# Splitting the 31-tap depthwise convolution on the Vector engine into two alternating running sums, with relaxed self-waits and a re-cut tap schedule

A Trainium2 kernel in raw Bass, reviewed for correctness before it was run.

## The reference

~~~python
import jax, jax.numpy as jnp
from jax import lax
import numpy as np
D_MODEL = 2048
BATCH = 1
SEQ = 512
DEPTH = 1
D_CONV = D_MODEL // 2
CONV_WIDTH = 31
D_POOL = D_MODEL // 2
POOL_WINDOWS = (2, 4, 8, 16)
N_POOL_GROUPS = len(POOL_WINDOWS)
POOL_GROUP_DIM = D_POOL // N_POOL_GROUPS
N_BRANCHES = 2
D_IN_PROJ = 2 * D_CONV + D_POOL + N_BRANCHES * D_MODEL
D_FF = 5632
FFN_CONV_WIDTH = 3
PLE_DIM = 256
EPS = 1e-6
kernel_name = "hybrid_conformer_pool_gated_block"
def rmsnorm(x, g):
    xf = x.astype(jnp.float32)
    y = xf * lax.rsqrt(jnp.mean(xf * xf, axis=-1, keepdims=True) + EPS) * g.astype(jnp.float32)
    return y.astype(x.dtype)
def layernorm(x, g, b):
    xf = x.astype(jnp.float32)
    mu = jnp.mean(xf, axis=-1, keepdims=True)
    var = jnp.mean(jnp.square(xf - mu), axis=-1, keepdims=True)
    y = (xf - mu) * lax.rsqrt(var + EPS) * g.astype(jnp.float32) + b.astype(jnp.float32)
    return y.astype(x.dtype)
def causal_depthwise_conv(u, w, b):
    k, c = w.shape
    y = lax.conv_general_dilated(
        u, w[:, None, :].astype(u.dtype),
        window_strides=(1,), padding=[(k - 1, 0)],
        dimension_numbers=("NWC", "WIO", "NWC"),
        feature_group_count=c)
    return y + b.astype(u.dtype)
def causal_pool_minus_self(u, window):
    uf = u.astype(jnp.float32)
    seq = uf.shape[1]
    cs = jnp.cumsum(uf, axis=1)
    shifted = jnp.pad(cs[:, :-window], ((0, 0), (window, 0), (0, 0)))
    count = jnp.minimum(jnp.arange(seq, dtype=jnp.float32) + 1.0, float(window))
    mean = (cs - shifted) / count[None, :, None]
    return (mean - uf).astype(u.dtype)
def setup_inputs(seed: int = 0) -> dict:
    key = jax.random.key(seed)
    ks = jax.random.split(key, 32)
    nrm = lambda k, shape, scale: jax.random.normal(k, shape, jnp.float32) * scale
    gain = lambda k, n: 1.0 + 0.01 * jax.random.normal(k, (n,), jnp.float32)
    return {
        "x": nrm(ks[0], (BATCH, SEQ, D_MODEL), 1.0),
        "p": nrm(ks[1], (DEPTH, BATCH, SEQ, PLE_DIM), 1.0),
        "mix_pre_g": gain(ks[2], D_MODEL),
        "w_in": nrm(ks[3], (D_MODEL, D_IN_PROJ), D_MODEL ** -0.5),
        "conv_a_w": nrm(ks[4], (CONV_WIDTH, D_CONV), CONV_WIDTH ** -0.5),
        "conv_a_b": nrm(ks[5], (D_CONV,), 0.01),
        "ln_a_g": gain(ks[6], D_CONV),
        "ln_a_b": nrm(ks[7], (D_CONV,), 0.01),
        "w_a_out": nrm(ks[8], (D_CONV, D_MODEL), D_CONV ** -0.5),
        "pool_w": nrm(ks[9], (N_POOL_GROUPS, POOL_GROUP_DIM, POOL_GROUP_DIM), POOL_GROUP_DIM ** -0.5),
        "pool_scale": 1.0 + 0.1 * jax.random.normal(ks[10], (D_POOL,), jnp.float32),
        "w_b_out": nrm(ks[11], (D_POOL, D_MODEL), D_POOL ** -0.5),
        "w_o": nrm(ks[12], (D_MODEL, D_MODEL), D_MODEL ** -0.5),
        "mix_post_g": gain(ks[13], D_MODEL),
        "ffn_pre_g": gain(ks[14], D_MODEL),
        "w_up": nrm(ks[15], (D_MODEL, 2 * D_FF), D_MODEL ** -0.5),
        "conv_f_w": nrm(ks[16], (FFN_CONV_WIDTH, 2 * D_FF), FFN_CONV_WIDTH ** -0.5),
        "conv_f_b": nrm(ks[17], (2 * D_FF,), 0.01),
        "w_down": nrm(ks[18], (D_FF, D_MODEL), D_FF ** -0.5),
        "ffn_post_g": gain(ks[19], D_MODEL),
        "w_ple": nrm(ks[20], (PLE_DIM, D_MODEL), PLE_DIM ** -0.5),
        "w_ple_gate": nrm(ks[21], (D_MODEL, D_MODEL), D_MODEL ** -0.5),
        "ple_post_g": gain(ks[22], D_MODEL),
    }
def reference(x, p, mix_pre_g, w_in, conv_a_w, conv_a_b, ln_a_g, ln_a_b, w_a_out,
              pool_w, pool_scale, w_b_out, w_o, mix_post_g, ffn_pre_g, w_up,
              conv_f_w, conv_f_b, w_down, ffn_post_g, w_ple, w_ple_gate, ple_post_g):
    bsz, seq, _ = x.shape
    for i in range(DEPTH):
        h = rmsnorm(x, mix_pre_g)
        proj = h @ w_in
        a_in, b_in, gates = jnp.split(proj, [2 * D_CONV, 2 * D_CONV + D_POOL], axis=-1)
        a_val, a_gate = jnp.split(a_in, 2, axis=-1)
        a = a_val * jax.nn.sigmoid(a_gate)
        a = causal_depthwise_conv(a, conv_a_w, conv_a_b)
        a = jax.nn.silu(layernorm(a, ln_a_g, ln_a_b))
        y_a = a @ w_a_out
        b_groups = b_in.reshape(bsz, seq, N_POOL_GROUPS, POOL_GROUP_DIM)
        pooled = jnp.stack(
            [causal_pool_minus_self(b_groups[:, :, g], w) for g, w in enumerate(POOL_WINDOWS)],
            axis=2)
        mixed = jnp.einsum("bsgc,gcd->bsgd", pooled, pool_w).reshape(bsz, seq, D_POOL)
        y_b = (mixed * pool_scale) @ w_b_out
        g_a, g_b = jnp.split(jax.nn.sigmoid(gates), N_BRANCHES, axis=-1)
        merged = g_a * y_a + g_b * y_b
        x = x + rmsnorm(merged @ w_o, mix_post_g)
        h2 = rmsnorm(x, ffn_pre_g)
        up = causal_depthwise_conv(h2 @ w_up, conv_f_w, conv_f_b)
        u_gate, u_val = jnp.split(up, 2, axis=-1)
        f = (jax.nn.gelu(u_gate, approximate=True) * u_val) @ w_down
        x = x + rmsnorm(f, ffn_post_g)
        e = (p[i] @ w_ple) * jax.nn.sigmoid(x @ w_ple_gate)
        x = x + rmsnorm(e, ple_post_g)
    return x
_drawn_inputs = setup_inputs
def setup_inputs(seed=0):
    import zlib
    import numpy as np
    out = dict(_drawn_inputs(seed))
    spreads = {}
    factors = {'mix_pre_g': 6.708,
     'conv_a_b': 23.226,
     'ln_a_g': 46.657,
     'ln_a_b': 49.544,
     'mix_post_g': 30.668,
     'ffn_pre_g': 36.441,
     'conv_f_b': 37.076,
     'ffn_post_g': 173.955,
     'ple_post_g': 200.0}
    for name, (base, spread) in spreads.items():
        noise = np.random.default_rng([zlib.crc32(name.encode()), seed]).standard_normal(out[name].shape)
        drawn = base * np.exp(spread * noise) if base else spread * noise
        out[name] = __import__('jax').numpy.asarray(drawn.astype(out[name].dtype))
    for name, factor in factors.items():
        out[name] = (out[name] * factor).astype(out[name].dtype)
    return out
~~~

## The kernel before

This version passed the check below.

Parts that the change does not touch are left out, as marked.

~~~python
from contextlib import ExitStack
import numpy as np
import concourse.bass as bass
from concourse import mybir
F32 = mybir.dt.float32
F32R = mybir.dt.float32r
ALU = mybir.AluOpType
ACT = mybir.ActivationFunctionType
P = 128
TOK = 512
BLK = TOK // P
D = 2048
DC = D // P
H = D // 2
HC = H // P
FF = 5632
FC = FF // P
CONV_W = 31
PAD = CONV_W - 1
WINDOWS = (2, 4, 8, 16)
PGD = H // len(WINDOWS)
PPAD = 16
FTAPS = 3
PLE = 256
PLEC = PLE // P
EPS = 1e-6
GRP = 4
NGRP = FC // GRP
UNIT = 8 * P
RAW, SLOTS, BANKS = 2, 4, 4
U_A = 0
U_B = U_A + 4 * HC
U_P = U_B + 2 * HC
U_M1 = U_P + 2
U_M2 = U_M1 + 3 * DC
U_O = U_M2 + 3 * DC
U_F = U_O + 2 * DC
U_L = U_F + 4 * FC + 8 * NGRP
U_G = U_L + 4
U_END = U_G + 2 * DC
T_A = DC
T_B = T_A + 2 * HC
T_P = T_B + HC
T_M1 = T_P + HC
T_M2 = T_M1 + 2 * DC
T_O = T_M2 + 2 * DC
T_F = T_O + DC
T_G = T_F + 2 * FC + DC * NGRP
Q_LN, Q_O, Q_X2, Q_F, Q_E = 0, HC, HC + DC, HC + 2 * DC, HC + 3 * DC
S_LN, S_X2, S_F, S_E = 0, HC, HC + DC, HC + 2 * DC
G_A, G_M1, G_M2, G_G = 0, HC, HC + DC, HC + 2 * DC
C_MIXPRE, C_MIXPOST, C_FFNPRE, C_FFNPOST, C_PLEPOST = 0, DC, 2 * DC, 3 * DC, 4 * DC
C_CAB = 5 * DC
C_LNG = C_CAB + HC
C_LNB = C_LNG + HC
C_PSC = C_LNB + HC
C_CAW = C_PSC + HC
C_CFB = C_CAW + CONV_W * HC
C_CFW = C_CFB + 2 * FC
C_ALL = C_CFW + FTAPS * 2 * FC
class At:
    def __init__(self, c, i=None, k=0):
        self.c, self.i, self.k = c, i, k
    def __add__(self, n):
        return At(self.c + n, self.i, self.k)
    def value(self):
        return self.c if self.i is None or self.k == 0 else self.i * self.k + self.c
    def slot(self, n):
        assert self.k % n == 0
        return self.c % n
    def raw_count(self):
        assert self.k % RAW == 0
        return At(16 * (self.c // RAW + 1), self.i, 16 * self.k // RAW)
class Tally:
    def __init__(self, eng, sem):
        self.eng, self.sem, self.at = eng, sem, At(0)
    def __call__(self, ins):
        ins.then_inc(self.sem, 1)
        self.at = self.at + 1
    def settle(self):
        self.eng.wait_ge(self.sem, self.at.value())
    def enter(self, i, per):
        self.base, self.at = self.at.c, At(self.at.c, i, per)
    def leave(self, n, per):
        assert self.at.c - self.base == per, f"the loop adds {self.at.c - self.base}, not {per}"
        self.at = At(self.base + n * per)
def build(nc, x, p, mix_pre_g, w_in, conv_a_w, conv_a_b, ln_a_g, ln_a_b, w_a_out, pool_w, pool_scale, w_b_out,
          w_o, mix_post_g, ffn_pre_g, w_up, conv_f_w, conv_f_b, w_down, ffn_post_g, w_ple, w_ple_gate,
          ple_post_g, out):
    xt_dram = nc.dram_tensor("xt_dram", (P, DC, TOK), F32, kind="Internal").ap()
    x2_dram = nc.dram_tensor("x2_dram", (P, DC, TOK), F32, kind="Internal").ap()
    ctx = ExitStack()
    with ctx:
        sem = lambda name: ctx.enter_context(nc.semaphore(name))
        cursor = [16512]
        def region(nbytes):
            at = cursor[0]
            cursor[0] += (nbytes + 63) // 64 * 64
            return at
        def place(name, shape, dt, offset):
            return nc.alloc_sbuf_tensor_at(name, shape, dt, offset=offset)
        FULL = DC * TOK * 4
        r_raw, r_whi, r_wlo = region(RAW * UNIT * 4), region(SLOTS * UNIT * 4), region(SLOTS * UNIT * 4)
        r1, r2, r3, r4 = region(FULL), region(FULL), region(FULL), region(FULL)
        r5 = region(HC * (PAD + TOK) * 4)
        w_raw = place("w_raw", [P, RAW, UNIT], F32, r_raw)
        w_hi = place("w_hi", [P, SLOTS, UNIT], F32R, r_whi)
        w_lo = place("w_lo", [P, SLOTS, UNIT], F32R, r_wlo)
        xg_hi = place("xg_hi", [P, DC, TOK], F32R, r1)
        xg_lo = place("xg_lo", [P, DC, TOK], F32R, r2)
        x2_back = place("x2_back", [P, DC, TOK], F32, r1)
        x3_hi = place("x3_hi", [P, DC, TOK], F32R, r2)
        y_nat = place("y_nat", [P, 2, BLK, TOK], F32, r2)
        xt = place("xt", [P, DC, TOK], F32, r3)
        pooled_hi = place("pooled_hi", [P, HC, TOK], F32R, r3)
        pooled_lo = place("pooled_lo", [P, HC, TOK], F32R, r3 + FULL // 2)
        merged = place("merged", [P, DC, TOK], F32, r3)
        x2 = place("x2", [P, DC, TOK], F32, r3)
        f_acc = place("f_acc", [P, DC, TOK], F32, r3)
        x3_lo = place("x3_lo", [P, DC, TOK], F32R, r3)
        x_nat = place("x_nat", [P, BLK, D], F32, r4)
        mixed_hi = place("mixed_hi", [P, HC, TOK], F32R, r4)
        mixed_lo = place("mixed_lo", [P, HC, TOK], F32R, r4 + FULL // 2)
        a_hi = place("a_hi", [P, HC, TOK], F32R, r4)
        a_lo = place("a_lo", [P, HC, TOK], F32R, r4 + FULL // 2)
        og = place("og", [P, DC, TOK], F32, r4)
# ... lines 127 to 133 left out
        pool_f = place("pool_f", [P, TOK], F32, r_pool + 12 * (PPAD + TOK))
        a_conv = place("a_conv", [P, HC, PAD + TOK], F32, r5)
        up_gate = place("up_gate", [P, 2 + TOK], F32, r5)
        up_val = place("up_val", [P, 2 + TOK], F32, r5 + 2112)
# ... lines 138 to 144 left out
        small = lambda name, shape: place(name, shape, F32, region(4 * int(np.prod(shape[1:]))))
        par = small("par", [P, C_ALL])
        ident = small("ident", [P, P])
        ones = small("ones", [P, P])
        diag = small("diag", [P, BLK, P])
        r_bc = small("r_bc", [P, TOK])
        sq = small("sq", [P, 2, TOK])
        acc = small("acc", [P, TOK])
        scaled = small("scaled", [P, TOK])
        sig = small("sig", [P, TOK])
        tmp = small("tmp", [P, TOK])
        conv_acc = small("conv_acc", [P, TOK])
        x_sums = small("x_sums", [P, 2 * BLK])
        x_sum = small("x_sum", [P, BLK])
# ... lines 159 to 163 left out
        ps = ctx.enter_context(nc.psum_tensor("ps", [P, 8, TOK], F32))
# ... lines 165 to 192 left out
        F_UP = lambda j: U_F if j == 0 else U_F + 4 * GRP + 24 * (j - 1)
        F_DOWN = lambda j: U_F + 4 * GRP + 24 * j + (4 * GRP if j < NGRP - 1 else 0)
        FT_UP = lambda j: T_F if j == 0 else T_F + 2 * GRP + 24 * (j - 1)
        FT_DOWN = lambda j: T_F + 2 * GRP + 24 * j + (2 * GRP if j < NGRP - 1 else 0)
        @block.sync
        def _(sp):
# ... lines 199 to 201 left out
            def load(u, src, width=P):
                if not (u.i is None and u.c < RAW):
                    sp.wait_ge(lo_ready, (u + (1 - RAW)).value())
                    sp.sem_inc(slots_freed, 1)
                s = u.slot(RAW)
                sp.dma_start(w_raw[:, s].rearrange("p (k n) -> p k n", n=width), src).then_inc(raw_in[s], 16)
            def column(u, w, col, halves=2):
                for h in range(halves):
                    load(u + h, w[:, 8 * h:8 * h + 8, bass.ds(col, P)])
            for h in range(2):
                for b in range(BLK):
# ... lines 213 to 229 left out
            def down(u, row, v):
                load(u, wdn[:, row:row + GRP, bass.ds(v, 2 * P)] if isinstance(row, int) else wdn[:, bass.ds(row, GRP), v:v + 2 * P], 2 * P)
            with sp.Fori(0, GRP) as c:
                column(At(F_UP(0), c, 4), wup, c * P)
# ... lines 234 to 279 left out
        def _(pe):
            pe.wait_ge(consts_ready, 2)
            def bank_free(t):
                if not (t.i is None and t.c < BANKS):
                    pe.wait_ge(tiles_taken, (t + (1 - BANKS)).value())
            def products(o, s, cols, hi, lo, start, stop):
                pe.matmul(o, w_hi[:, s, cols], hi, start=start, stop=False)
                pe.matmul(o, w_hi[:, s, cols], lo, start=False, stop=False)
                return pe.matmul(o, w_lo[:, s, cols], hi, start=False, stop=stop)
            def tile(u, t, hi, lo, chunks=DC, arrives=None):
                bank_free(t)
                for k in range(chunks):
                    if k % 8 == 0:
                        pe.wait_ge(lo_ready, (u + (k // 8 + 1)).value())
                    if arrives is not None:
                        pe.wait_ge(arrives, k + 1)
                    last = products(ps[:, t.slot(BANKS)], (u + k // 8).slot(SLOTS), slice(k % 8 * P, (k % 8 + 1) * P),
# ... lines 297 to 319 left out
            pe.wait_ge(par_ready, 1)
            n = CONV_W * HC // 2
            for j in range(2):
                pe.transpose(ps[:, B_PAR, C_CAW + j * n:C_CAW + (j + 1) * n], par_nat[0:n, 1 + j], ident[0:n, 0:n])
# ... lines 324 to 328 left out
            with pe.Fori(0, HC // 2) as i:
                for j in range(4):
                    tile(At(U_A + 2 * j, i, 8), At(T_A + j, i, 4), xg_hi, xg_lo, arrives=xg_ready if j == 0 else None)
            with pe.Fori(0, 2) as i:
                for j in range(4):
                    tile(At(U_B + 2 * j, i, 8), At(T_B + j, i, 4), xg_hi, xg_lo)
            for n in range(2):
                u = At(U_P + n)
                pe.wait_ge(lo_ready, (u + 1).value())
                for j in range(4):
                    g, mo = 2 * n + j // 2, j % 2
# ... lines 340 to 364 left out
            spread(3)
            def up(u, t, c, arrives=None):
                for j in range(2):
                    tile(u + (4 * c + 2 * j), t + (2 * c + j), xg_hi, xg_lo, arrives=arrives if j == 0 else None)
# ... lines 369 to 371 left out
            def down(u, t, half):
                for v in range(DC // 2):
                    pe.wait_ge(lo_ready, (u + (v + 1)).value())
                    for j in range(2):
                        bank_free(t + (2 * v + j))
# ... lines 377 to 383 left out
            with pe.Fori(0, (NGRP - 1) // 2) as i:
                for s in range(2):
                    for c in range(GRP):
                        up(At(F_UP(1 + s), i, 48), At(FT_UP(1 + s), i, 48), c)
                    pe.wait_ge(g_ready, At(GRP * (1 + s), i, 2 * GRP).value())
                    down(At(F_DOWN(s), i, 48), At(FT_DOWN(s), i, 48), s)
            pe.wait_ge(g_ready, FC)
# ... lines 391 to 427 left out
        def _(act):
            f = act.activation
            def split(u):
                act.wait_ge(raw_in[u.slot(RAW)], u.raw_count().value())
                f(w_hi[:, u.slot(SLOTS)], w_raw[:, u.slot(RAW)], ACT.Copy).then_inc(hi_ready, 1)
            def step(u, ahead=True):
                act.wait_ge(units_done, (u + 1).value())
                if ahead:
                    split(u + SLOTS)
            def standard_deviation(n, total, src):
                f(std[:], src, ACT.Sqrt, bias=eps[:], scale=1.0 / total).then_inc(std_ready, 1)
            for j, (v, n) in enumerate(((mix_pre_g, DC), (mix_post_g, DC), (ffn_pre_g, DC), (ffn_post_g, DC), (ple_post_g, DC),
                                        (conv_a_b, HC), (ln_a_g, HC), (ln_a_b, HC), (pool_scale, HC))):
                row = j * DC if j < 5 else C_CAB + (j - 5) * HC
                act.dma_start(par_nat[row:row + n, 0], v.rearrange("(c p) -> c p", p=P)).then_inc(par_in0, 16)
            taps = conv_a_w.rearrange("k (c p) -> (k c) p", p=P)
            n = CONV_W * HC // 2
            for j in range(2):
                act.dma_start(par_nat[0:n, 1 + j], taps[j * n:(j + 1) * n]).then_inc(par_in1, 16)
            act.dma_start(par_nat[0:2 * FC, 3], conv_f_b.rearrange("(c p) -> c p", p=P)).then_inc(par_in1, 16)
            for k in range(FTAPS):
                act.dma_start(par_nat[0:2 * FC, 4 + k], conv_f_w[k].rearrange("(c p) -> c p", p=P)).then_inc(par_in1, 16)
            act.wait_ge(par_ready, 1)
            for h in range(2):
                act.wait_ge(x_in[h], 16 * BLK)
                for b in range(BLK):
                    if h + b > 0:
                        act.wait_ge(x_squares, h * BLK + b)
                    f(sq[:].rearrange("p a t -> p (a t)"), x_nat[:, b, h * H:(h + 1) * H], ACT.Square,
                      accum_out=x_sums[:, h * BLK + b:h * BLK + b + 1]).then_inc(x_squares, 1)
                    for c in (2 * (h * BLK + b), 2 * (h * BLK + b) + 1):
                        act.wait_ge(x_turned, c + 1)
                        f(xg_hi[:, c], ps[:, c % BANKS], ACT.Identity, scale=par[:, C_MIXPRE + c:C_MIXPRE + c + 1]).then_inc(xg_hi_ready, 1)
                    if h == 1:
                        split(At(b))
# ... lines 463 to 465 left out
            def sigmoid(t):
                act.wait_ge(tiles_taken, (t + 1).value())
                f(sig[:], scaled[:], ACT.Sigmoid).then_inc(sigmoid_ready, 1)
            with act.Fori(0, HC // 2) as i:
# ... lines 470 to 481 left out
            for n in range(2):
                step(At(U_P + n))
                for j in range(4):
                    c = 4 * n + j
                    f(mixed_hi[:, c], ps[:, (T_P + c) % BANKS], ACT.Identity, scale=par[:, C_PSC + c:C_PSC + c + 1]).then_inc(mixed_hi_ready, 1)
            with act.Fori(0, 3 * DC // 16) as i:
                for j in range(4):
# ... lines 489 to 493 left out
            for j in range(4):
                u = At(U_M1 + 9 * DC // 4 + 3 * j)
                step(u)
                for c in (2 * j, 2 * j + 1):
                    act.wait_ge(centred, c + 1)
                    if c >= 2:
                        act.wait_ge(squares_added, c - 1)
                    f(sq[:, c % 2], a_conv[:, c, PAD:], ACT.Square).then_inc(squares_ready, 1)
                step(u + 1)
                sigmoid(At(T_M1 + 3 * DC // 2 + 2 * j))
# ... lines 504 to 506 left out
            for c in range(HC):
                act.wait_ge(ln_scaled, c + 1)
                if c > 0:
                    act.wait_ge(a_ready, c)
                f(tmp[:], scaled[:] if c % 2 == 0 else conv_acc[:], ACT.Silu, bias=par[:, C_LNB + c:C_LNB + c + 1]).then_inc(silu_ready, 1)
                act.wait_ge(silu_ready, c + 1)
                f(a_hi[:, c], tmp[:], ACT.Copy).then_inc(a_hi_ready, 1)
# ... lines 514 to 523 left out
            with act.Fori(0, DC // 4) as i:
                for j in range(4):
                    u = At(U_O + 2 * j, i, 8)
                    step(u)
                    step(u + 1)
                    act.wait_ge(tiles_taken, At(T_O + j - 1, i, 4).value())
                    f(og[:, bass.ds(i * 4 + j, 1)], ps[:, j:j + 1], ACT.Identity, scale=par[:, bass.ds(i * 4 + (C_MIXPOST + j), 1)])
                    f(sq[:, j % 2], ps[:, j], ACT.Square).then_inc(squares_ready, 1)
            act.wait_ge(sums_done, 2)
            standard_deviation(3, D, ps[:, B_SUM, 0:BLK])
            for c in range(DC):
                act.wait_ge(x2_ready, c + 1)
                f(xg_hi[:, c], x2[:, c], ACT.Identity, scale=par[:, C_FFNPRE + c:C_FFNPRE + c + 1]).then_inc(x2g_hi_ready, 1)
                if c >= 2:
                    act.wait_ge(squares_added, S_X2 + c - 1)
                f(sq[:, c % 2], x2[:, c], ACT.Square).then_inc(squares_ready, 1)
            def param(base, q):
                return par[:, q.c + base:q.c + base + 1] if q.i is None else par[:, bass.ds(q.i * q.k + (q.c + base), 1)]
            def up(u, t, q, half, first=False):
                def high(c):
                    act.wait_ge(ff_ready, (q + (c + 1)).value())
                    f(g_hi[:, half, c], ff_prod[:], ACT.Copy).then_inc(g_hi_ready, 1)
                def first_tap(dst, src, c, j):
                    act.wait_ge(tiles_taken, (t + (2 * c + j + 1)).value())
                    f(dst[:], src[:, 0:TOK], ACT.Identity, scale=param(C_CFW + j * FC, q + c),
                      bias=param(C_CFB + j * FC, q + c)).then_inc(first_tap_ready, 1)
                for c in range(GRP):
# ... lines 551 to 558 left out
                    step(u + (4 * c + 2))
                    act.wait_ge(gate_conv_ready, (q + (c + 1)).value())
                    f(gelu_g[:], gate_c[:], ACT.Gelu_apprx_tanh).then_inc(gelu_ready, 1)
                    step(u + (4 * c + 3))
# ... lines 563 to 573 left out
            for v in range(DC // 2):
                step(At(F_DOWN(NGRP - 1) + v))
                for j in range(2):
                    m = 2 * v + j
                    act.wait_ge(tiles_taken, FT_DOWN(NGRP - 1) + m + 1)
                    if m >= 2:
                        act.wait_ge(squares_added, S_F + m - 1)
                    f(sq[:, m % 2], f_acc[:, m], ACT.Square).then_inc(squares_ready, 1)
            for n in range(4):
                step(At(U_L + n))
# ... lines 584 to 591 left out
            def gate(u, t, m, j, ahead=True):
                step(u, ahead)
                step(u + 1, ahead)
                f(sig[:], ps[:, j], ACT.Sigmoid).then_inc(sigmoid_ready, 1)
                act.wait_ge(tiles_taken, (t + 1).value())
                act.wait_ge(squares_added, (m + (S_E + j - 1)).value())
                src = e_buf[:, bass.ds(m.i * m.k + (m.c + j), 1)] if m.i is not None else e_buf[:, m.c + j:m.c + j + 1]
                f(sq[:, j % 2], src, ACT.Square).then_inc(squares_ready, 1)
            with act.Fori(0, DC // 4 - 1) as i:
                for j in range(4):
# ... lines 602 to 613 left out
        def _(dve):
# ... lines 615 to 617 left out
            def split(u):
                dve.wait_ge(hi_ready, (u + 1).value())
                s = u.slot(SLOTS)
                dve.tensor_tensor(w_lo[:, s], w_raw[:, u.slot(RAW)], as_f32(w_hi[:, s]), ALU.subtract).then_inc(lo_ready, 1)
            def step(u):
                split(u + SLOTS)
            def scale_tile(dst, t):
                dve.tensor_tensor(dst, ps[:, t.slot(BANKS)], r_bc[:], ALU.mult).then_inc(tiles_taken, 1)
            def factor(n, dst=r_bc):
                dve.wait_ge(std_ready, n)
                op(dve.reciprocal(rstd[:], std[:]))
                op.settle()
                for b in range(BLK):
                    ins = dve.tensor_scalar(diag[:, b], ident[:], rstd[:, b:b + 1], None, ALU.mult)
                ins.then_inc(diag_ready, 1)
                dve.wait_ge(spread_done, n if n == 1 else n + 1)
                op(dve.tensor_copy(dst[:], ps[:, B_BC]))
                op.settle()
            def clear_acc():
                op(dve.memset(acc[:], 0.0))
                op.settle()
            def low(dst, src, hi, done):
                dve.tensor_tensor(dst, src, as_f32(hi), ALU.subtract).then_inc(done, 1)
            def scaled_low(dst, src, scale, hi, done):
                dve.scalar_tensor_tensor(out=dst, in0=src, scalar=scale, in1=as_f32(hi), op0=ALU.mult, op1=ALU.subtract).then_inc(done, 1)
            def normed(dst, src, g):
                op(dve.scalar_tensor_tensor(out=dst, in0=src, scalar=g, in1=r_bc[:], op0=ALU.mult, op1=ALU.mult))
            def add_squares(slot, made, added):
                dve.wait_ge(squares_ready, made)
                if not isinstance(added, int) or added > 0:
                    dve.wait_ge(squares_added, added)
                dve.tensor_tensor(acc[:], acc[:], sq[:, slot], ALU.add).then_inc(squares_added, 1)
            dve.wait_ge(par_turned, 1)
            dve.tensor_copy(par[:, 0:C_CAW], ps[:, B_PAR, 0:C_CAW]).then_inc(par_ready, 1)
            dve.wait_ge(par_ready, 1)
            for c in range(DC):
                dve.wait_ge(xg_hi_ready, c + 1)
                scaled_low(xg_lo[:, c], ps[:, c % BANKS], par[:, C_MIXPRE + c:C_MIXPRE + c + 1], xg_hi[:, c], xg_ready)
                dve.tensor_copy(xt[:, c], ps[:, c % BANKS]).then_inc(tiles_taken, 1)
                if c >= HC and c % 2 == 1:
                    split(At((c - HC) // 2))
            dve.wait_ge(x_squares, 2 * BLK)
            dve.tensor_tensor(x_sum[:], x_sums[:, 0:BLK], x_sums[:, BLK:2 * BLK], ALU.add).then_inc(x_sums_ready, 1)
            dve.wait_ge(par_turned, 2)
            op(dve.tensor_copy(par[:, C_CAW:C_CFB], ps[:, B_PAR, C_CAW:C_CFB]))
            op(dve.tensor_copy(par[:, C_CFB:C_ALL], ps[:, B_PAR2, 0:C_ALL - C_CFB]))
            dve.wait_ge(consts_ready, 3 + PPAD)
            factor(1)
            op(dve.memset(a_conv[:, :, 0:PAD], 0.0))
            clear_acc()
            def conv_taps(c, first, last):
                chunk = lambda k: flat(a_conv[:, bass.ds(c, 1), k:k + TOK])
                for k in range(first, last):
                    weight = par[:, bass.ds(c + (C_CAW + k * HC), 1)]
                    op.settle()
                    if k == 0:
                        op(dve.tensor_scalar(conv_acc[:], chunk(0), weight, par[:, bass.ds(c + C_CAB, 1)], ALU.mult, ALU.add))
                    else:
                        dst = chunk(PAD) if k == CONV_W - 1 else conv_acc[:]
                        op(dve.scalar_tensor_tensor(out=dst, in0=chunk(k), scalar=weight, in1=conv_acc[:], op0=ALU.mult, op1=ALU.add))
                if last == CONV_W:
                    op.settle()
                    op(dve.tensor_tensor(acc[:], acc[:], chunk(PAD), ALU.add))
            per = 2 + CONV_W + 1
            with dve.Fori(0, HC // 2) as i:
                op.enter(i, per)
                for j in range(2):
                    u, t = At(U_A + 4 * j, i, 8), At(T_A + 2 * j, i, 4)
                    taps = ((5, 11), (11, 17), (17, 24), (24, CONV_W)) if j == 1 else ((0, 0), (0, 0), (0, 0), (0, 5))
                    step(u)
                    conv_taps(i, *taps[0])
                    step(u + 1)
                    scale_tile(scaled[:], t)
                    conv_taps(i, *taps[1])
                    step(u + 2)
                    conv_taps(i, *taps[2])
                    step(u + 3)
                    scale_tile(tmp[:], t + 1)
                    dve.wait_ge(tiles_taken, (t + 2).value())
                    dve.wait_ge(sigmoid_ready, At(G_A + j + 1, i, 2).value())
                    op(dve.tensor_tensor(flat(a_conv[:, bass.ds(i * 2 + j, 1), PAD:]), tmp[:], sig[:], ALU.mult))
                    conv_taps(i, *taps[3])
            op.leave(HC // 2, per)
            def gated(dst, t, sigmoids, done):
                dve.wait_ge(sigmoid_ready, sigmoids.value())
                dve.tensor_tensor(dst, ps[:, t.slot(BANKS)], sig[:], ALU.mult).then_inc(done, 1)
            op(dve.memset(u_pool[:, 0:PPAD], 0.0))
            dve.wait_ge(xt_out, 16)
            def pooled_low(c):
                dve.wait_ge(pooled_hi_ready, c + 1)
                low(pooled_lo[:, c], pool_f[:], pooled_hi[:, c], pooled_ready)
            for c in range(HC):
                w = WINDOWS[c // 2]
                step(At(U_B + 2 * c))
                if c > 0:
                    pooled_low(c - 1)
                conv_taps(HC // 2, 4 * c, min(4 * c + 4, CONV_W))
                step(At(U_B + 2 * c + 1))
                scale_tile(u_pool[:, PPAD:], At(T_B + c))
                dve.wait_ge(tiles_taken, T_B + c + 1)
                have, s = 1, u_pool
                while have < w:
                    dst = s_pool[:, have.bit_length() % 2]
                    op.settle()
                    op(dve.tensor_tensor(dst[:, 2 * have - 1:], s[:, 2 * have - 1:], s[:, have - 1:PPAD + TOK - have], ALU.add))
                    s, have = dst, 2 * have
                op.settle()
                op(dve.tensor_tensor(pool_f[:, 0:w - 1], s[:, PPAD:PPAD + w - 1], inv_count[:, 0:w - 1], ALU.mult))
                op.settle()
                op(dve.tensor_tensor(pool_f[:, 0:w - 1], pool_f[:, 0:w - 1], u_pool[:, PPAD:PPAD + w - 1], ALU.subtract))
                dve.scalar_tensor_tensor(out=pool_f[:, w - 1:], in0=s[:, PPAD + w - 1:], scalar=1.0 / w,
                                         in1=u_pool[:, PPAD + w - 1:], op0=ALU.mult, op1=ALU.subtract).then_inc(pool_f_ready, 1)
                dve.wait_ge(pool_f_ready, c + 1)
            pooled_low(HC - 1)
            for n in range(2):
                step(At(U_P + n))
                for j in range(4):
                    c = 4 * n + j
                    dve.wait_ge(mixed_hi_ready, c + 1)
                    scaled_low(mixed_lo[:, c], ps[:, (T_P + c) % BANKS], par[:, C_PSC + c:C_PSC + c + 1], mixed_hi[:, c], tiles_taken)
            per = CONV_W + 1
            with dve.Fori(0, 3 * DC // 16) as i:
                op.enter(i, per)
                for j in range(4):
                    c = i + (HC // 2 + 1)
                    taps = ((8 * j, 8 * j + 3), (8 * j + 3, 8 * j + 5), (8 * j + 5, min(8 * j + 8, CONV_W)))
                    u, t = At(U_M1 + 3 * j, i, 12), At(T_M1 + 2 * j, i, 8)
                    step(u)
                    conv_taps(c, *taps[0])
                    step(u + 1)
                    scale_tile(scaled[:], t)
                    conv_taps(c, *taps[1])
                    step(u + 2)
                    gated(flat(merged[:, bass.ds(i * 4 + j, 1)]), t + 1, At(G_M1 + j + 1, i, 4), tiles_taken)
                    conv_taps(c, *taps[2])
            op.leave(3 * DC // 16, per)
            op.settle()
            dve.tensor_scalar(acc[:], acc[:], 1.0 / H, None, ALU.mult).then_inc(mean_sum_ready, 1)
            dve.wait_ge(spread_done, 2)
            op(dve.tensor_copy(tmp[:], ps[:, B_BC]))
            clear_acc()
            for j in range(4):
                u, t = At(U_M1 + 9 * DC // 4 + 3 * j), At(T_M1 + 3 * DC // 2 + 2 * j)
                step(u)
                for c in (2 * j, 2 * j + 1):
                    dve.tensor_tensor(a_conv[:, c, PAD:], a_conv[:, c, PAD:], tmp[:], ALU.subtract).then_inc(centred, 1)
                step(u + 1)
                scale_tile(scaled[:], t)
                for c in (2 * j, 2 * j + 1):
                    add_squares(c % 2, Q_LN + c + 1, S_LN + c)
                step(u + 2)
                gated(merged[:, 3 * DC // 4 + j], t + 1, At(G_M1 + 3 * DC // 4 + j + 1), tiles_taken)
            factor(2, dst=acc)
            n_buf = (scaled, conv_acc)
            for c in range(HC):
                if c >= 2:
                    dve.wait_ge(silu_ready, c - 1)
                dve.scalar_tensor_tensor(out=n_buf[c % 2][:], in0=a_conv[:, c, PAD:], scalar=par[:, C_LNG + c:C_LNG + c + 1],
                                         in1=acc[:], op0=ALU.mult, op1=ALU.mult).then_inc(ln_scaled, 1)
                if c > 0:
                    dve.wait_ge(a_hi_ready, c)
                    low(a_lo[:, c - 1], tmp[:], a_hi[:, c - 1], a_ready)
            dve.wait_ge(a_hi_ready, HC)
            low(a_lo[:, HC - 1], tmp[:], a_hi[:, HC - 1], a_ready)
            with dve.Fori(0, DC // 4) as i:
                for j in range(4):
# ... lines 784 to 788 left out
                    gated(tmp[:], t + 1, At(G_M2 + j + 1, i, 4), tiles_taken)
                    dve.wait_ge(tiles_taken, (t + 2).value())
                    m = flat(merged[:, bass.ds(i * 4 + j, 1)])
                    dve.tensor_tensor(m, m, tmp[:], ALU.add).then_inc(merged_ready, 1)
            clear_acc()
            for c in range(DC):
                dve.wait_ge(merged_hi_ready, c + 1)
                low(xg_lo[:, c], merged[:, c], xg_hi[:, c], merged_split)
            with dve.Fori(0, DC // 4) as i:
                for j in range(4):
                    u, t = At(U_O + 2 * j, i, 8), At(T_O + j, i, 4)
                    step(u)
                    step(u + 1)
                    dve.wait_ge(squares_ready, At(Q_O + j + 1, i, 4).value())
                    dve.wait_ge(tiles_taken, t.value())
                    dve.tensor_tensor(acc[:], acc[:], sq[:, j % 2], ALU.add).then_inc(tiles_taken, 1)
            factor(3)
            clear_acc()
            dve.wait_ge(xt_in, 16)
            t_buf = (scaled, conv_acc)
            def x2_tail(c):
                dve.wait_ge(x2g_hi_ready, c + 1)
                scaled_low(xg_lo[:, c], x2[:, c], par[:, C_FFNPRE + c:C_FFNPRE + c + 1], xg_hi[:, c], x2g_ready)
                add_squares(c % 2, Q_X2 + c + 1, S_X2 + c)
            for c in range(DC):
                op(dve.tensor_tensor(t_buf[c % 2][:], og[:, c], r_bc[:], ALU.mult))
                op.settle()
                dve.tensor_tensor(x2[:, c], xt[:, c], t_buf[c % 2][:], ALU.add).then_inc(x2_ready, 1)
                if c > 0:
                    x2_tail(c - 1)
# ... lines 819 to 821 left out
            def param(base, q):
                return par[:, q.c + base:q.c + base + 1] if q.i is None else par[:, bass.ds(q.i * q.k + (q.c + base), 1)]
            def up(u, t, q, half, first=False):
                def last_taps(dst, src, c, j, tally):
                    dve.wait_ge(first_tap_ready, At(2 * (q.c + c) + j + 1, q.i, 2 * q.k).value())
                    dve.wait_ge(tiles_taken, (t + (2 * c + j + 1)).value())
                    op(dve.scalar_tensor_tensor(out=dst[:], in0=src[:, 1:1 + TOK], scalar=param(C_CFW + 2 * FC + j * FC, q + c),
                                                in1=dst[:], op0=ALU.mult, op1=ALU.add))
                    op.settle()
                    tally(dve.scalar_tensor_tensor(out=dst[:], in0=src[:, 2:2 + TOK], scalar=param(C_CFW + 4 * FC + j * FC, q + c),
                                                   in1=dst[:], op0=ALU.mult, op1=ALU.add))
                def product(c):
                    last_taps(val_c, up_val, c, 1, op)
                    op.settle()
                    dve.wait_ge(gelu_ready, (q + (c + 1)).value())
                    dve.tensor_tensor(ff_prod[:], gelu_g[:], val_c[:], ALU.mult).then_inc(ff_ready, 1)
                def product_low(c):
                    dve.wait_ge(g_hi_ready, (q + (c + 1)).value())
                    low(g_lo[:, half, c], ff_prod[:], g_hi[:, half, c], g_ready)
                for c in range(GRP):
# ... lines 842 to 856 left out
            def down(u, t, last=False):
                for v in range(DC // 2):
                    step(u + v)
                    for j in range(2):
                        m = 2 * v + j
                        dve.tensor_tensor(f_acc[:, m], f_acc[:, m], ps[:, (t + m).slot(BANKS)], ALU.add).then_inc(tiles_taken, 1)
                        if last and m > 0:
                            add_squares((m - 1) % 2, Q_F + m, S_F + m - 1)
# ... lines 865 to 867 left out
            dve.wait_ge(f_zero, 1)
            per = 2 * GRP * 3
            with dve.Fori(0, (NGRP - 1) // 2) as i:
                op.enter(i, per)
                for s in range(2):
                    up(At(F_UP(1 + s), i, 48), At(FT_UP(1 + s), i, 48), At(GRP * (1 + s), i, 2 * GRP), 1 - s)
                    down(At(F_DOWN(s), i, 48), At(FT_DOWN(s), i, 48))
            op.leave((NGRP - 1) // 2, per)
            for k in range(PLEC):
                dve.wait_ge(p_hi_ready, k + 1)
# ... lines 878 to 883 left out
            for n in range(4):
# ... lines 885 to 889 left out
                for c in range(4 * n, 4 * n + 4):
                    normed(t_buf[c % 2][:], f_acc[:, c], par[:, C_FFNPOST + c:C_FFNPOST + c + 1])
                    op.settle()
                    dve.tensor_tensor(x2_back[:, c], x2_back[:, c], t_buf[c % 2][:], ALU.add).then_inc(x3_ready, 1)
                    if c > 0:
                        x3_low(c - 1)
            x3_low(DC - 1)
            def gate(u, t, m, j, ahead=True):
# ... lines 898 to 900 left out
                n = m + j
                e = flat(e_buf[:, bass.ds(m.i * m.k + n.c, 1)]) if m.i is not None else e_buf[:, n.c]
                dve.wait_ge(sigmoid_ready, (n + (G_G + 1)).value())
                dve.tensor_tensor(e, e, sig[:], ALU.mult).then_inc(tiles_taken, 1)
                add_squares(j % 2, (n + (Q_E + 1)).value(), (n + S_E).value())
            with dve.Fori(0, DC // 4 - 1) as i:
                for j in range(4):
# ... lines 908 to 911 left out
            for c in range(DC):
                normed(t_buf[c % 2][:], e_buf[:, c], par[:, C_PLEPOST + c:C_PLEPOST + c + 1])
                op.settle()
                dve.tensor_tensor(x2_back[:, c], x2_back[:, c], t_buf[c % 2][:], ALU.add).then_inc(y_ready, 1)
NAMES = ["x", "p", "mix_pre_g", "w_in", "conv_a_w", "conv_a_b", "ln_a_g", "ln_a_b", "w_a_out", "pool_w", "pool_scale",
         "w_b_out", "w_o", "mix_post_g", "ffn_pre_g", "w_up", "conv_f_w", "conv_f_b", "w_down", "ffn_post_g", "w_ple",
         "w_ple_gate", "ple_post_g"]
def kernel(**inputs):
# ... lines 920 to 923 left out
    for name in NAMES:
        a = np.ascontiguousarray(inputs[name])
        arrays[f"in_{name}"] = a
        args.append(nc.dram_tensor(f"in_{name}", a.shape, mybir.dt.from_np(a.dtype), kind="ExternalInput").ap())
    out = nc.dram_tensor("out_0", (1, TOK, D), F32, kind="ExternalOutput").ap()
# ... lines 929 to 932 left out
~~~

## The change

The 31 taps of the causal depthwise convolution formed one dependent chain, so every Vector instruction waited for the one before it. The change keeps two partial sums, even taps in `conv_acc` and odd taps in `sq[:, 1]`, which is idle during these phases. Each tap after tap 0 then waits only for the instruction before the previous one, through `settle(but=1)`. One added instruction joins the two sums in place, and the taps are shared out anew over the A and B phases to fill the slack there.

~~~diff
--- before.py
+++ after.py
@@ -76,10 +76,10 @@
         self.eng, self.sem, self.at = eng, sem, At(0)
     def __call__(self, ins):
         ins.then_inc(self.sem, 1)
         self.at = self.at + 1
-    def settle(self):
-        self.eng.wait_ge(self.sem, self.at.value())
+    def settle(self, but=0):
+        self.eng.wait_ge(self.sem, (self.at + -but).value())
     def enter(self, i, per):
         self.base, self.at = self.at.c, At(self.at.c, i, per)
     def leave(self, n, per):
         assert self.at.c - self.base == per, f"the loop adds {self.at.c - self.base}, not {per}"
@@ -666,25 +666,30 @@
             op(dve.memset(a_conv[:, :, 0:PAD], 0.0))
             clear_acc()
             def conv_taps(c, first, last):
                 chunk = lambda k: flat(a_conv[:, bass.ds(c, 1), k:k + TOK])
+                sums = (conv_acc[:], sq[:, 1])
                 for k in range(first, last):
                     weight = par[:, bass.ds(c + (C_CAW + k * HC), 1)]
-                    op.settle()
+                    op.settle(but=1 if k > 0 else 0)
                     if k == 0:
-                        op(dve.tensor_scalar(conv_acc[:], chunk(0), weight, par[:, bass.ds(c + C_CAB, 1)], ALU.mult, ALU.add))
+                        op(dve.tensor_scalar(sums[0], chunk(0), weight, par[:, bass.ds(c + C_CAB, 1)], ALU.mult, ALU.add))
+                    elif k == 1:
+                        op(dve.tensor_scalar(sums[1], chunk(1), weight, None, ALU.mult))
                     else:
-                        dst = chunk(PAD) if k == CONV_W - 1 else conv_acc[:]
-                        op(dve.scalar_tensor_tensor(out=dst, in0=chunk(k), scalar=weight, in1=conv_acc[:], op0=ALU.mult, op1=ALU.add))
+                        op(dve.scalar_tensor_tensor(out=sums[k % 2], in0=chunk(k), scalar=weight, in1=sums[k % 2],
+                                                    op0=ALU.mult, op1=ALU.add))
                 if last == CONV_W:
                     op.settle()
+                    op(dve.tensor_tensor(chunk(PAD), sums[0], sums[1], ALU.add))
+                    op.settle()
                     op(dve.tensor_tensor(acc[:], acc[:], chunk(PAD), ALU.add))
-            per = 2 + CONV_W + 1
+            per = 2 + CONV_W + 2
             with dve.Fori(0, HC // 2) as i:
                 op.enter(i, per)
                 for j in range(2):
                     u, t = At(U_A + 4 * j, i, 8), At(T_A + 2 * j, i, 4)
-                    taps = ((5, 11), (11, 17), (17, 24), (24, CONV_W)) if j == 1 else ((0, 0), (0, 0), (0, 0), (0, 5))
+                    taps = ((7, 13), (13, 19), (19, 26), (26, CONV_W)) if j == 1 else ((0, 0), (0, 0), (0, 0), (0, 7))
                     step(u)
                     conv_taps(i, *taps[0])
                     step(u + 1)
                     scale_tile(scaled[:], t)
@@ -705,14 +710,15 @@
             dve.wait_ge(xt_out, 16)
             def pooled_low(c):
                 dve.wait_ge(pooled_hi_ready, c + 1)
                 low(pooled_lo[:, c], pool_f[:], pooled_hi[:, c], pooled_ready)
+            B_TAPS = (0, 6, 12, 17, 22, 25, 28, 30, CONV_W)
             for c in range(HC):
                 w = WINDOWS[c // 2]
                 step(At(U_B + 2 * c))
                 if c > 0:
                     pooled_low(c - 1)
-                conv_taps(HC // 2, 4 * c, min(4 * c + 4, CONV_W))
+                conv_taps(HC // 2, B_TAPS[c], B_TAPS[c + 1])
                 step(At(U_B + 2 * c + 1))
                 scale_tile(u_pool[:, PPAD:], At(T_B + c))
                 dve.wait_ge(tiles_taken, T_B + c + 1)
                 have, s = 1, u_pool
@@ -734,9 +740,9 @@
                 for j in range(4):
                     c = 4 * n + j
                     dve.wait_ge(mixed_hi_ready, c + 1)
                     scaled_low(mixed_lo[:, c], ps[:, (T_P + c) % BANKS], par[:, C_PSC + c:C_PSC + c + 1], mixed_hi[:, c], tiles_taken)
-            per = CONV_W + 1
+            per = CONV_W + 2
             with dve.Fori(0, 3 * DC // 16) as i:
                 op.enter(i, per)
                 for j in range(4):
                     c = i + (HC // 2 + 1)
~~~

## The check

The check is the build for the chip, then a run in the instruction-level simulator with its race detector on. The run must end, and the outputs must be finite and agree with the reference within bounds. The ways it can end:

A. it passes
B. a data race: two accesses to the same memory (SBUF, PSUM or DRAM) that nothing orders, a PSUM bank conflict among them
C. a semaphore race: a wait that different increments can meet, or an increment or clear that is not ordered with a wait and can change what the wait sees
D. deadlock or hang: instructions wait on each other for ever, whether the build finds the cycle, the simulator stops, or the run times out
E. NaN or inf turns up in an output or on the way
F. wrong values: finite, but they differ from the reference by more than the check allows
G. a read of memory that was never written or still holds another tile's data, or an access out of bounds
H. the build refuses the kernel: no space, an operand or instruction that the hardware rules do not allow, or a check of the builder such as low-precision accumulation
I. the chip stops the program with an error

## The review, before the run

**Order between taps.** `op.settle(but=1 if k > 0 else 0)` leaves only the newest tallied instruction outstanding. Tap k reads and rewrites `sums[k % 2]`, last written by tap k-2. The outstanding instruction is tap k-1, on the other sum, or an unrelated tallied one. Tap 0 settles fully, so the previous channel's join has finished reading both sums before tap 0 and tap 1 overwrite them.

**Split points, where another tallied instruction can be the newest.**
- A phase, j=0: the write of `a_conv` channel 2i precedes tap 0. At i=0 this is the channel being convolved, and tap 0 waits in full.
- A phase, j=1, before tap 26: the outstanding instruction writes channel 2i+1, while the tap reads channel i. These are never equal. Taps 24 and 25 are done, and tap 27 then waits for the write.
- A phase, tap 7: only tap 6 may be in flight. Tap 5, its source, is done.
- B phase, from c=1 on: the newest tallied instruction is the `pool_f[:, 0:w - 1]` subtract. The full `op.settle()` just before it has retired all earlier taps. The single tap 30 at c=7 needs tap 28, which is long finished.

**In-place result.** The join writes `chunk(PAD)`, which overlaps the reads of every tap. The full `op.settle()` before it retires all taps. A second one stands before `acc` reads the result.

**`sq[:, 1]` against the Scalar engine.** The input squares write both halves of `sq`. The Vector engine passes `dve.wait_ge(x_squares, 2 * BLK)`, all eight, before any tap. The next Scalar writes shown are the LayerNorm squares behind `act.wait_ge(centred, c + 1)`. The Vector engine raises `centred` only after `op.leave(3 * DC // 16, per)` and a full `op.settle()`. `Q_LN` is 0, so no square is counted between these two uses. `sq` has its own `small` region, so nothing aliases it. The left-out Scalar lines of the A and M1 loops deserve the least trust here, but their visible task is sigmoids and weight splits.

**`sig` and `tmp`.** The Scalar engine overwrites `sig` after a later `scale_tile(scaled[:], t)`. For j=0, tap 0 retires the reader of `sig` and `tmp`. For j=1, tap 27 does. Both precede the next `scale_tile`.

**Counts.** The A loop tallies 2 products, 31 taps, the join and the `acc` add, which is 35 = `2 + CONV_W + 2`. The M1 loop has 31 + 2 = 33 = `CONV_W + 2`. `leave` asserts both. B is unrolled. Inside a loop the wait value is i·per + c − 1, which is right because `At.__add__` keeps `i` and `k`.

**Intermediate waits on `op`.** Two increments can now be outstanding, but both come from one in-order engine, so the value N-1 names one instruction. The Tensor engine already waits this way on `lo_ready` while later splits are in flight.

**Coverage of taps.** A is (0,7), (7,13), (13,19), (19,26), (26,31). `B_TAPS` has nine bounds for eight trips, contiguous from 0 to 31. M1 is unchanged and reaches 31 once per trip. Channels 0–3, 4 and 5–7 are each done once, after their data is written.

**Initialisation and operands.** Tap 1 writes `sums[1]` with `tensor_scalar(..., None, ALU.mult)`, the form already used for `diag`, so no stale square enters the sum. The bias enters once, at tap 0. All operands are fp32 `[P, TOK]` in SBUF from partition 0. The Trainium skill's VectorE page warns that same-engine read-after-write needs a semaphore, and every such pair here keeps one.

**Numerics.** Only the order of an fp32 sum of 31 products changes, which is far below any plausible bound.

**Progress.** No new wait on another engine appears. The new self-waits ask only for increments of instructions already issued.

Chances: A 94%, B 2%, C 1%, D 0.5%, E 0.3%, F 1%, G 0.4%, H 0.6%, I 0.2%.

Forecast: A

## The result

The version passed the check.

## An earlier try

An earlier version of this change failed with a data race:

~~~text
RaceCondition: Single-core race (core 0)
READ(a_conv_77) without proper synchronization with prior op WRITE(a_conv_77) which is DVE instruction #55, but this READ is only synchronized with DVE instructions through #54.
Prior Instruction I-7199 : DVE TensorTensor out=[dt.float32@a_conv_77_set:R[DVE_tmp_7206][[4336, 128], [1, 512]]] in=[dt.float32@tmp_96_set:[[512, 128], [1, 512]], dt.float32@sig_95_set:[[512, 128], [1, 512]]] op=AluOpType.mult  update:S[dve_chain]++1
Current Instruction I-7213 : DVE TensorScalarPtr out=[dt.float32@conv_acc_97_set:[[512, 128], [1, 512]]] in=[dt.float32@a_conv_77_set:R[DVE_tmp_7218][[4336, 128], [1, 512]], dt.float32@par_87_set:R[DVE_tmp_7224][[712, 128], [1, 1]], dt.float32@par_87_set:R[DVE_tmp_7230][[712, 128], [1, 1]]] op0=AluOpType.mult reverse0=False op1=AluOpType.add reverse1=False apply_transpose=False is_tensor_scalar_addr=False is_scalar_tensor_tensor=False is_tensor_tensor_scan=False negate_second_output=False  update:S[dve_chain]++1
~~~

From that version to this one:

~~~diff
--- before.py
+++ after.py
@@ -664,19 +664,19 @@
             dve.wait_ge(consts_ready, 3 + PPAD)
             factor(1)
             op(dve.memset(a_conv[:, :, 0:PAD], 0.0))
             clear_acc()
             def conv_taps(c, first, last):
                 chunk = lambda k: flat(a_conv[:, bass.ds(c, 1), k:k + TOK])
                 sums = (conv_acc[:], sq[:, 1])
                 for k in range(first, last):
                     weight = par[:, bass.ds(c + (C_CAW + k * HC), 1)]
-                    op.settle(but=1)
+                    op.settle(but=1 if k > 0 else 0)
                     if k == 0:
                         op(dve.tensor_scalar(sums[0], chunk(0), weight, par[:, bass.ds(c + C_CAB, 1)], ALU.mult, ALU.add))
                     elif k == 1:
                         op(dve.tensor_scalar(sums[1], chunk(1), weight, None, ALU.mult))
                     else:
                         op(dve.scalar_tensor_tensor(out=sums[k % 2], in0=chunk(k), scalar=weight, in1=sums[k % 2],
                                                     op0=ALU.mult, op1=ALU.add))
                 if last == CONV_W:
                     op.settle()
~~~

## Which parts matter

Each of these was run through the same check:

- the change without its part at lines 670 to 681 (from `for k in range(first, last):`) of the kernel before: was refused by the build ("AssertionError: the loop adds 32, not 33 /   line 930, in kernel: build(nc, *args, out) /   line 613, in build: @block.vector")
- the change without its part at lines 686 to 686 (from `taps = ((5, 11), (11, 17), (17, 24), (24, CONV_W)) if j == 1 else ((0,`) of the kernel before: passed the check

## Why

The change makes each tap after tap 0 wait for the tallied instruction before the newest one. It holds because the tallied instruction that may then be outstanding neither writes what the next tap reads or writes nor reads what it writes, and tap 0 keeps the full wait.

**Tap 0 in the A loop.** With `j` = 0, the taps come right after the tallied write `flat(a_conv[:, bass.ds(i * 2 + j, 1), PAD:])`. The taps read channel `i`. The two channels agree only where 2i + j = i, which is i = 0 and j = 0. There, tap 0 reads the 512 elements starting at 0 of channel 0, and the write fills elements 30 and up, so they overlap.

The line `op.settle(but=1 if k > 0 else 0)` waits for that write. The earlier try had `op.settle(but=1)` for every tap and failed exactly here. The tool names a `mult` of `tmp` and `sig` into `a_conv` as instruction #55. The reader is a tensor-scalar with `mult` and `add` into `conv_acc`, which is the form of tap 0, ordered only "through #54". The printed difference between the two versions is that one line.

**The other place where the `a_conv` write is newest.** With `j` = 1, tap 26 follows the write of channel 2i + 1 and leaves it outstanding. It reads channel `i`, which is never 2i + 1, so the relaxed wait is enough. The run with the old A cut put this point before tap 24 and passed too. The new A cut is therefore not needed for correctness.

**The two sums.** From k = 2 on, tap k rewrites `sums[k % 2]`, last written by tap k-2. Leaving one instruction outstanding retires tap k-2 and leaves at most tap k-1, on the other sum, or at a split point an unrelated tallied instruction. With `but=2`, tap k-2 itself could be in flight (not run).

**The in-place join.** `op(dve.tensor_tensor(chunk(PAD), sums[0], sums[1], ALU.add))` overwrites data that every tap reads in part. The `op.settle()` before it retires all taps. The `op.settle()` after it retires the join before the `acc` add reads the result, and with that also frees both sums for the next channel.

**`sq[:, 1]` as a sum.** The input squares on the Scalar engine are over after `dve.wait_ge(x_squares, 2 * BLK)`, that is all 8 of them. The next squares in the printed code wait with `act.wait_ge(centred, c + 1)`. The Vector engine raises `centred` only after the last M1 trip and a full `op.settle()`. Dropping that order could let a square land in a running sum (not run).

**Counts.** A trip of the A loop tallies 2 + 31 + 2 = 35, and a trip of the M1 loop 31 + 2 = 33. The run without the tap part was refused with "the loop adds 32, not 33". That part ends at the `per` line of the A loop, so A went back to 34 on both sides. The M1 loop then tallied 31 + 1 = 32 against its new `per` of 33. This shows that the counts of the join and of `per` must move together. It says nothing about races.

**What the evidence does not settle.** No run tests the new `B_TAPS` cut or the use of `sq[:, 1]` by leaving it out. These rest on the code and on the pass. No timing is shown, so the gain is open.

## On a chip

The pass leaves open whether the chip shows the same order and how much time the change saves. The Trainium skill's VectorE page reports stale same-engine reads where no semaphore stands between two Vector instructions. The code keeps a counted wait for each such pair found here, but no chip run is shown.

## The review in hindsight

The forecast was right. The deciding step was "At i=0 this is the channel being convolved, and tap 0 waits in full." It solved for the one trip where the written and the read channel coincide, and that is the access on which the earlier try raced. The next bullet, that channels 2i+1 and i are "never equal", closed the other place where the write is outstanding. The count of 33 for the M1 loop agrees with the build's refusal of the version with the part left out.

One reason was true but not what makes the wait necessary. The review says "Tap 0 settles fully, so the previous channel's join has finished reading both sums". The join is already retired by the `op.settle()` between it and the `acc` add. The full wait at tap 0 is needed for the `a_conv` write at i = 0 and j = 0. The conclusion stands, but the sentence gives that wait a duty that another line performs.

## What to carry to other kernels

When a wait for all earlier work becomes a wait for all but the newest, list at every split point what the newest instruction can be. It need not belong to the chain that was relaxed. Where reader and writer use different index formulas, solve for the trips in which they coincide, trip 0 first. When a body gains a tallied instruction, move the per-trip count of every loop that calls it.
